# A change to a kernel

A Trainium2 kernel in raw Bass. Each change is traced through the code before it is run; then its result is given, and at the end why.

## The inputs

From the reference program:

~~~python
D_MODEL = 1024
BATCH = 1
SEQ = 256
DEPTH = 1
CHUNK = 64
N_HEADS = 8
HEAD_DIM = 64
ATTN_WIDTH = N_HEADS * HEAD_DIM
N_IDX_HEADS = 4
IDX_DIM = 64
TOPK_MAX = 256
Q_BLOCK = 128
POOL_WINDOWS = (2, 4, 8, 16)
N_POOL_GROUPS = 4
POOL_WIDTH = 512
POOL_GROUP = POOL_WIDTH // N_POOL_GROUPS
N_BRANCHES = 2
PEER_HEADS = 8
PEER_QDIM = 128
PEER_HALF = PEER_QDIM // 2
N_KEYS = 128
N_EXPERTS = N_KEYS * N_KEYS
PEER_TOPK = 16
TOKEN_BLOCK = 128
EPS = 1e-6
IN_SIZES = (ATTN_WIDTH, HEAD_DIM, HEAD_DIM, N_IDX_HEADS * IDX_DIM, IDX_DIM, N_IDX_HEADS, POOL_WIDTH, N_BRANCHES * D_MODEL)
IN_WIDTH = sum(IN_SIZES)
D_RNN = 1344
RNN_BLOCKS = 16
RNN_BLOCK_W = D_RNN // RNN_BLOCKS
RNN_CONV_W = 4
LRU_C = 8.0
N_HEADS_2 = 16
N_KV = 4
GROUP = N_HEADS_2 // N_KV
CMP_LEN = 32
CMP_STRIDE = 16
CMP_HIDDEN = 128
SEL_LEN = 64
N_SELECT = 16
WINDOW = 512
Q_BLOCK_2 = 64
D_FF = 3 * D_MODEL
FFN_CONV_W = 3
NEG = -1e30
FORCE = 1e6
_drawn_inputs = setup_inputs
def setup_inputs(seed=0):
    out = dict(first_inputs(seed))
    for name, value in second_inputs(seed + 1).items():
        if name != "x":
            out[name + "_2"] = value
    return out
def setup_inputs(seed=0):
    import zlib
    import numpy as np
    out = dict(_drawn_inputs(seed))
    spreads = {}
    factors = {'g_norm1': 2.867,
     'g_q': 8.0,
     'g_k': 8.0,
     'g_ik': 4.374,
     'norm1_g_2': 6.183,
     'rg_b_a_2': 25.105,
     'rg_b_x_2': 8.0,
     'q_norm_g_2': 8.0,
     'k_cmp_norm_g_2': 46.894,
     'k_slc_norm_g_2': 8.0,
     'k_win_norm_g_2': 8.0,
     'cmp_pe_k_2': 8.0,
     'cmp_pe_v_2': 22.74,
     'norm2_g_2': 13.347,
     'ffn_conv_b_2': 13.43,
     'rnn_conv_b_2': 3.92}
    for name, (base, spread) in spreads.items():
        noise = np.random.default_rng([zlib.crc32(name.encode()), seed]).standard_normal(out[name].shape)
        drawn = base * np.exp(spread * noise) if base else spread * noise
        out[name] = jnp.asarray(drawn.astype(out[name].dtype))
    for name, factor in factors.items():
        out[name] = (out[name] * factor).astype(out[name].dtype)
    return out
~~~

## The kernel

This version passes the check below. Parts that the changes do not touch are left out, as marked.

~~~python
from contextlib import ExitStack
import numpy as np
import concourse.bass as bass
from concourse import mybir
from concourse.alu_op_type import AluOpType as ALU
ACT = mybir.ActivationFunctionType
F32 = mybir.dt.float32
F32R = mybir.dt.float32r
U32 = mybir.dt.uint32
AX_X = mybir.AxisListType.X
P = 128
S = 256
T = S // P
D = 1024
KC = D // P
NB = 512
# ... lines 17 to 21 left out
HD = 64
MASKED = -1e30
# ... lines 24 to 41 left out
TW = 3 * RW // 2
RT_N = -(-RN // TW)
RG_N = -(-RB // 3)
GATES = 48
H2, KV = 16, 4
KC2, VC2, KS2, VS2, KW2, VW2, MR2, MA2 = 1024, 1280, 1536, 1792, 2048, 2304, 2560, 3584
# ... lines 48 to 91 left out
def build_program(nc, a, out):
    ctx = ExitStack()
    with ctx:
        names = {}
        def sem(name):
            if name not in names:
                names[name] = ctx.enter_context(nc.semaphore(name))
            return names[name]
# ... lines 100 to 125 left out
        PS = ctx.enter_context(nc.psum_tensor("PS", [P, 8, NB], F32))
# ... lines 127 to 148 left out
        Z = take(T, Z1B * NB)
# ... lines 150 to 194 left out
        Z2 = take(T, Z2W)
        C2 = take(704)
        NSG = take(T, 48)
        XN2 = take(T, D)
# ... lines 199 to 205 left out
        GATE_IN = XN2.rearrange("p t d -> p (t d)")[:, 0:2 * S].rearrange("p (k s) -> p k s", k=2)
        M2 = XN2
        N2 = take(T, D)
# ... lines 209 to 218 left out
        trir = onehot[:, 0, 0, 0:P]
        take = carve(at_rt)
        CT2 = take(2, KV + 1, S)
        LB2 = take(3, 2, NB)
        SQ2 = KT2.rearrange("p c s -> p (c s)").rearrange("p (t n) -> p t n", t=T)
        PZ = N2
        PZT = CT2.rearrange("p a g s -> p (a g s)")[:, 0:KC * S].rearrange("p (c s) -> p c s", c=KC)
# ... lines 226 to 230 left out
        XN4 = XN2
# ... lines 232 to 237 left out
        causal = C2[:, 0:512].rearrange("p (t s) -> p t s", t=T)
# ... lines 239 to 263 left out
        def product(pe, out_, stat, mov, start, stop, **kw):
            if not isinstance(stat, Pair):
                return pe.matmul(out_, stat, mov, start=start, stop=stop, **kw)
            (sh, sl), (mh, ml) = tuple(stat), tuple(mov)
            pe.matmul(out_, sh, mh, start=start, stop=False, **kw)
            pe.matmul(out_, sh, ml, start=False, stop=False, **kw)
            return pe.matmul(out_, sl, mh, start=False, stop=stop, **kw)
        hT = Pair((hTh[:, :, :], hTl[:, :, :]))
        TURNS = ("n1", "m1", "n2", "n3", "q2", "c2", "k2", "pz", "m2", "n4")
        def turned_by(tag, n):
            return KC // 2 * TURNS.index(tag) + n
        KEPT = {"m1": KC, "q2": KC, "k2": KC, "c2": 2 * KC, "pz": KC}
        def kept_by(tag, n):
            return sum(KEPT.get(other, 0) for other in TURNS[:TURNS.index(tag)]) + n
# ... lines 278 to 287 left out
        def z_bank(i, t):
            return ((2, 0), (1, 3))[i][t] if i < 2 else 4 + (2 * i + t) % 4
# ... lines 290 to 311 left out
        def units2():
            for t in range(T):
                for hp in range(H2 // 2):
                    g = 2 * hp // (H2 // KV)
                    yield dict(t=t, n=(t + 1) * P, hp=hp,
                               q=[QT2[lo:lo + HD, hp, t * P:(t + 1) * P] for lo in (0, HD)],
                               k=[KT2[lo:lo + HD, g:2 * KV:KV, 0:(t + 1) * P] for lo in (0, HD)],
                               v=[[[Z2[:, j, vo + g * HD:vo + (g + 1) * HD] for j in range(t + 1)]
                                   for vo in (VS2, VW2)]] * 2,
                               out=[PS[lo:lo + HD, 6 + hp // 4, hp % 4 * P:(hp % 4 + 1) * P] for lo in (0, HD)])
        ATTN = {"a1": (list(units1()), 1, LB1, PT1, asm1), "a2": (list(units2()), 2, LB2, PT2, asm2)}
# ... lines 323 to 356 left out
        def _(pe):
# ... lines 358 to 363 left out
            def transposes(tag, src, ready, n_ready, first_half=None):
                pe.wait_ge(sem(ready), first_half or n_ready)
                for c in range(KC):
                    if first_half and c == KC // 2:
                        pe.wait_ge(sem(ready), n_ready)
                    turn(src, c)
# ... lines 370 to 434 left out
            def cmp_values(t):
                for h in range(H2):
                    lo, hp = HD * (h % 2), h // 2
                    pe.matmul(PS[lo:lo + HD, 6 + hp // 4, hp % 4 * P:(hp % 4 + 1) * P], vcmp[lo:lo + HD, :],
                              PZT[lo:lo + HD, hp, t * P:(t + 1) * P], start=(hp % 4 == 0), stop=False,
                              skip_group_check=True)
            def attention(tag):
                units, nb, LB, PT, asm = ATTN[tag]
                n = len(units)
                def logits(u):
# ... lines 445 to 450 left out
                    for e in range(2):
                        if tag == "a1":
                            pe.wait_ge(sem("chosen"), x["t"] + 1)
                            dst, mask = banks[:, e, 0, :], bias1[:, x["t"], 0:x["n"]]
                        else:
                            dst = banks[:, e, :, x["n"] - P:x["n"]]
                            mask = trir.unsqueeze(1).broadcast_to([P, nb, P])
                        last = pe.matmul(dst, identr[:, :], mask, start=False, stop=True, skip_group_check=True)
# ... lines 459 to 470 left out
                def values(u):
                    x = units[u]
                    if tag == "a2" and u == n // 2:
                        pe.wait_ge(sem("attn2_split"), 2)
                        cmp_values(1)
                    pe.wait_ge(sem(f"{tag}_kept_even"), u + 1)
                    pe.wait_ge(sem(f"{tag}_kept_odd"), u + 1)
                    blocks = x["n"] // P
                    for r in range(nb):
                        for j in range(blocks):
                            for e in range(2):
                                i = r * blocks + j
                                last = pe.matmul(x["out"][e], x["v"][e][r][j], PT[:, u % 2, e, i * P:(i + 1) * P],
                                                 start=tag == "a1" and j == 0, stop=tag == "a1" and j == blocks - 1,
# ... lines 485 to 492 stand in the diff
                        values(u - 3)
            pe.wait_ge(sem("small_loaded"), SMALL_ALL)
            norm_transposes("n1", XN1)
            for j in range(4):
                wait_used(pe, f"ada{j}")
                ada(j)
            def z1(i):
                if i >= 2:
# ... lines 501 to 554 left out
            pe.wait_ge(sem("turned_kept"), kept_by("m1", KC))
            def out1(*quarters, done=None):
                token_major("out1", MT1, lambda t, o: 5 + 2 * t, quarters=quarters, bank_done=done)
# ... lines 558 to 563 left out
            out1(2, 3, done="out1_done")
# ... lines 565 to 603 left out
            def gates(g):
# ... lines 605 to 609 left out
                for j in range(4):
                    dst = PS[:, 4 + g % 2, j * P:(j + 1) * P]
                    pe.matmul(dst, rows[:, j, :], high_[:, j, :], start=True, stop=False)
                    last = pe.matmul(dst, rows[:, j, :], rest[:, j, :], start=False, stop=True)
# ... lines 614 to 630 left out
            for c in range(KC):
                last = pe.matmul(PS[:, 2 + c // 4, (c % 4) * P:(c % 4 + 1) * P],
                                 adaT[:, 40 + c:41 + c].broadcast_to([P, P]), ident[:, :], start=True, stop=True)
# ... lines 634 to 656 left out
            norm_transposes("n3", XN2)
# ... lines 658 to 681 left out
            def z2(i):
# ... lines 683 to 686 left out
                if i >= 4:
                    pe.wait_ge(sem("z2_kept"), 2 * (i - 1))
                token_major(f"z{i}", hT, lambda t, o: z_bank(i, t))
# ... lines 690 to 692 left out
            pe.wait_ge(sem("z2_kept"), 2)
            for t in range(T):
                for k in range(2):
                    last = pe.transpose(PS[:, 2, (2 * t + k) * 32:(2 * t + k) * 32 + GATES // 2],
                                        GATE_IN[GATE_ROWS, k, t * P:(t + 1) * P], ident[GATE_ROWS, GATE_ROWS])
            last.then_inc(sem("gates_turned"), 1)
            z2(2)
            z2(3)
            pe.wait_ge(sem("gates_kept"), 3)
            transposes("q2", N2, "n2_filled", 1)
# ... lines 703 to 713 stand in the diff
                kv = q // 2
                wait_loaded(pe, "cmp", q)
                w = slot("cmp", q, P)
                ls = range(q % 2 * CLEN // 4, (q % 2 + 1) * CLEN // 4)
                for l in ls:
                    last = pe.matmul(PS[:, kv, 0:(KV + 1) * NCMP], w[:, l % (CLEN // 4), :],
# ... lines 720 to 726 stand in the diff
                    wait_quarter("ro", n)
                    w = slot("ro", n, D)
                    for t in range(T):
                        for o in range(T):
                            ins = product(pe, PS[:, 4 + 2 * t + o, :], hT[:, n % 8, t * P:(t + 1) * P],
                                          w[:, 0, o * NB:(o + 1) * NB], start=(n == 0), stop=(n == RT_N - 1))
                    free_slot("ro", n, ins)
            pe.wait_ge(sem("z2_kept"), 2 * Z2B)
# ... lines 735 to 743 left out
            pe.wait_ge(sem("kcmp_kept"), 1)
            for t in range(T):
                for h in range(H2):
                    lo, g = HD * (h % 2), h // (H2 // KV)
                    o = (t * H2 // 2 + h // 2) * 16
                    last = pe.matmul(PS[:, 3 * (h % 2), o:o + 16],
                                     QT2[lo:lo + HD, h // 2, t * P:(t + 1) * P],
                                     kcmp[lo:lo + HD, 2, g * 16:(g + 1) * 16], start=True, stop=True)
# ... lines 752 to 760 stand in the diff
                token_major(f"ao{half}", hT, lambda t, o, half=half: 4 + 2 * t + half,
                            bank_done="ao_done" if half else None)
            transposes("m2", M2, "m2_ready", 4, first_half=2)
            for half in range(2):
                token_major(f"oo{half}", hT, lambda t, o, half=half: 4 + 2 * t + half, mixed=(half == 0),
                            bank_done="oo_done" if half else None)
            norm_transposes("n4", XN4)
            for f in range(F_B):
# ... lines 769 to 782 left out
        def _(act):
# ... lines 784 to 789 left out
            def round_quarter(b, r=0):
# ... lines 791 to 793 left out
                act.activation(high[:, b % RING, :], ring[:, b % RING, :],
                               ACT.Copy).then_inc(rounded[b % RING], 1)
# ... lines 796 to 803 left out
            def sumsq(tag, XN, ready=None):
# ... lines 805 to 812 left out
                act.activation(tiny[:, 4:4 + T], tiny[:, 0:T], ACT.Sqrt, scale=1.0 / D,
                               bias=eps[:, 0:1]).then_inc(sem("norm_root"), 1)
                act.wait_ge(sem("norm_inverse"), nth_norm(tag, 1, 1))
                for half in range(2):
                    cs = slice(half * NB, (half + 1) * NB)
                    act.activation(XN[:, 0, cs], X[:, 0, cs], ACT.Copy,
                                   scale=tiny[:, 6:7]).then_inc(sem("norm_scaled_first"), 1)
            def split_high(tag, scale=None):
                for c in range(0, KC, 2):
                    if scale:
                        act.wait_ge(sem("turned"), turned_by(tag, c // 2 + 1))
                        act.activation(hTh[:, c, :], PS[:, c // 2, 0:S], ACT.Identity, scale=scale(c))
                        ins = act.activation(hTh[:, c + 1, :], PS[:, c // 2, S:2 * S], ACT.Identity, scale=scale(c + 1))
                    else:
# ... lines 827 to 833 stand in the diff
                    if scale:
                        kw["scale"] = scale(c)
# ... lines 836 to 842 stand in the diff
                def exps(u):
                    x = units[u]
                    act.wait_ge(sem(f"{tag}_negmax"), u + 1)
                    if u >= 3:
                        act.wait_ge(sem(f"{tag}_turned"), 2 * (u - 2))
                    banks, rows = logit_banks(u, x, nb), pair_rows(LB, u % 3, x, nb)
                    for e in range(2):
                        for r in range(nb):
                            i = nb * e + r
                            act.activation(rows[:, e, r, :], banks[:, e, r, :], ACT.Exp,
                                           bias=asm[:, 0, u % 3, i:i + 1],
                                           accum_out=asm[:, 1, u % 3, i:i + 1]).then_inc(sem(f"{tag}_exp"), 1)
                def kept(u):
                    x = units[u]
                    act.wait_ge(sem(f"{tag}_turned"), 2 * u + 1)
                    if u >= 2:
                        act.wait_ge(sem(f"{tag}_values"), u - 1)
# ... lines 860 to 869 stand in the diff
                act.wait_ge(sem("a2_values"), (t + 1) * H2 // 2)
                for i in range(2):
                    act.activation(hTh[:, 4 * i:4 * i + 4, t * P:(t + 1) * P],
                                   PS[:, 6 + i, :].rearrange("p (c q) -> p c q", c=4),
                                   ACT.Copy).then_inc(sem("attn2_rounded"), 1)
            act.wait_ge(sem("small_loaded"), SMALL_ALL)
            act.wait_ge(sem("eps_set"), 1)
            sumsq("n1", XN1)
            ahead("in0", 0, 1)
            split_high("n1")
            def z1(i):
                wait_product(f"in{i}")
                for t in range(T):
                    act.activation(Z[:, t, i * NB:(i + 1) * NB], PS[:, 4 + (2 * i + t) % 4, :],
                                   ACT.Copy).then_inc(sem("z_kept"), 1)
# ... lines 885 to 890 left out
            def root1(heads, ready, scale, bias):
                act.wait_ge(sem(ready), 1)
                act.activation(st1[:, 1, :].rearrange("p (t h) -> p t h", t=T)[:, :, heads],
                               st1[:, 2, :].rearrange("p (t h) -> p t h", t=T)[:, :, heads], ACT.Sqrt, scale=scale,
# ... lines 895 to 900 left out
            act.activation(NT1[:, 6, :], PS[:, 3, 0:S], ACT.Copy)
            act.activation(NT1[:, 7, :], PS[:, 3, S:2 * S], ACT.Copy, scale=col("gain1", 7)).then_inc(sem("ik1_kept"), 1)
# ... lines 903 to 924 left out
            act.activation(mixT.rearrange("p g s -> p (g s)"), PS[:, 2:4, :].rearrange("p b n -> p (b n)"),
                           ACT.Copy).then_inc(sem("pool_means_kept"), 1)
# ... lines 927 to 929 left out
            for g in range(4):
                act.activation(poolT[:, g, :], PS[:, g // 2, (g % 2) * S:(g % 2 + 1) * S], ACT.Copy,
                               scale=col("spool", g)).then_inc(sem("pool_kept"), 1)
            act.wait_ge(sem("qk1_turned"), 1)
            for c in range(2):
                act.activation(NT1[:, 2 * c:2 * c + 2, :].rearrange("p c s -> p (c s)"), PS[:, c, :], ACT.Copy,
                               scale=col("gain1", 0)).then_inc(sem("qk1_kept"), 1)
# ... lines 937 to 942 left out
            for t in range(T):
                for half in range(2):
                    act.activation(y_pool[:, t, half * NB:(half + 1) * NB], PS[:, 4 + (2 + 2 * t + half) % 4, :],
                                   ACT.Copy).then_inc(sem("y_pool_kept"), 1)
            act.wait_ge(sem("lam_abs"), 1)
            act.activation(sp[0:TW, 1, :], sp[0:TW, 0, :], ACT.Exp, scale=-1.0).then_inc(sem("lam_exp"), 1)
            attention("a1")
            for t in range(T):
                act.wait_ge(sem("a1_values"), (t + 1) * H1 // 2)
                act.activation(OT1[:, :, t * P:(t + 1) * P], PS[:, 6 + t, :].rearrange("p (c q) -> p c q", c=4),
                               ACT.Copy).then_inc(sem("attn1_kept"), 1)
            keep_turned("m1", MT1)
            act.wait_ge(sem("ada_summed"), 8)
            act.activation(adaT[:, 24:40], PS[:, 7, 24:40], ACT.Copy).then_inc(sem("ada_copied"), 1)
            for i in range(2):
                act.wait_ge(sem("ada_summed"), 9 + i)
                act.activation(gate1[:, i * NB:(i + 1) * NB], PS[:, i, :],
                               ACT.Copy).then_inc(sem("gate1_kept"), 1)
# ... lines 961 to 963 left out
            for i in range(2):
                for j in range(2):
                    wait_product(f"pq{i}", 2 * j + 1)
                    act.activation(QTP[:, 4 * i + 2 * j:4 * i + 2 * j + 2, :].rearrange("p c s -> p (c s)"),
                                   PS[:, 4 + 2 * i + j, :], ACT.Copy).then_inc(sem("peer_q_kept"), 1)
            for i in range(8):
                t, q, p = i // 4, i // 2 % 2, i % 2
                act.wait_ge(sem("peer_scored"), i // 2 + 1)
                act.activation(SX[:, t, :, :].rearrange("p (h w) n -> p w h n", w=2)[:, p, 4 * q:4 * q + 4, :],
                               PS[:, i, :].rearrange("p (h n) -> p h n", h=4),
                               ACT.Copy).then_inc(sem("scores_kept"), 1)
# ... lines 975 to 993 left out
            def second_rest(g):
                act.wait_ge(sem("second_ready"), g + 1)
                for j in range(4):
                    ins = act.activation(fours(onehot[:, 2, g % 2, :])[:, j, :], fours(second[:, g % 2, :])[:, j, :],
                                         ACT.Copy, scale=gate_rest[:, 4 * g + j:4 * g + j + 1])
# ... lines 999 to 1016 left out
            for i in range(2):
                act.activation(gate2[:, i * NB:(i + 1) * NB], PS[:, 2 + i, :], ACT.Copy).then_inc(sem("gate2_kept"), 1)
            def round_weights(m, r=0):
                act.activation(hTh[:, m % 4, :], region[:, bass.ds(m * S + r * (4 * S), S)],
                               ACT.Copy).then_inc(sem("weights_rounded"), 1)
# ... lines 1022 to 1034 left out
            sumsq("n3", XN2, "x2_ready")
# ... lines 1036 to 1052 left out
            def decay(n):
                act.activation(decay_at(n), RT[0:TW, n, :], ACT.Exp,
                               scale=sp[0:TW, 6, n:n + 1]).then_inc(sem("decay_exp"), 1)
            def root(n):
                act.wait_ge(sem("decay_exp"), TILE_ORDER.index(n) + 1)
                act.activation(RT[0:TW, n, :], RT[0:TW, n, :], ACT.Tanh,
                               scale=sp[0:TW, 7, n:n + 1]).then_inc(sem("tanh_done"), 1)
            def tiles(b, j):
                return b[0:TW, j, :].rearrange("p b s -> p (b s)")
            for i in range(RT_N):
                wait_product("ry", i)
                act.activation(RGT[0:TW, i, :], PS[0:TW, y_bank(i), 0:S], ACT.Copy).then_inc(sem("r_kept"), 1)
                if i == RT_N - 1:
                    act.activation(GATE_IN[GATE_ROWS, 1, :], PS[GATE_ROWS, y_bank(i), 0:S],
                                   ACT.Copy).then_inc(sem("gates_kept"), 1)
# ... lines 1068 to 1075 left out
                    act.wait_ge(sem("tanh_done"), RT_N)
                    act.wait_ge(sem("xc_used"), 3)
                    act.activation(tiles(XC, ROOT_ORDER[j]), tiles(RT, ROOT_ORDER[j]),
                                   ACT.Sqrt).then_inc(sem("root_tanh"), 1)
            for j in range(3):
                ahead("z0", j)
                act.wait_ge(sem("r_kept"), RT_N)
                act.activation(tiles(RGT, ROOT_ORDER[j]), tiles(RGT, ROOT_ORDER[j]),
                               ACT.Gelu_apprx_tanh).then_inc(sem("rec_gelu"), 1)
# ... lines 1085 to 1092 stand in the diff
                act.wait_ge(sem("z2_kept"), 2 * blocks)
                for t in range(T):
                    act.activation(SQ2[:, t, o:o + n], Z2[:, t, src:src + n], ACT.Square).then_inc(sem("sq2"), 1)
            def root2(heads, ready, scale, bias):
                act.wait_ge(sem(ready), 1)
                act.activation(st2[:, 1, :].rearrange("p (t h) -> p t h", t=T)[:, :, heads],
                               st2[:, 2, :].rearrange("p (t h) -> p t h", t=T)[:, :, heads], ACT.Sqrt, scale=scale,
                               bias=eps[:, bias:bias + 1]).then_inc(sem("qk2_root"), 1)
            squares(0, 0, 1024, 2)
            z2(2)
            act.wait_ge(sem("gates_turned"), 1)
            act.activation(NSG.rearrange("p t (k n) -> p (t k) n", k=2),
                           PS[:, 2, 0:128].rearrange("p (u n) -> p u n", u=4)[:, :, 0:GATES // 2],
                           ACT.Copy).then_inc(sem("gates_kept"), 1)
            ahead("z3", 0)
            root2(slice(0, H2), "q2_summed", 1.0, 1)
            z2(3)
            keep_turned("q2", QT2, lambda c: col("gainq"))
            z2(4)
            squares(0, KS2, 256, 4)
            squares(256, KW2, 256, 5)
            z2(5)
            for c in range(KC // 2):
                act.wait_ge(sem("turned"), turned_by("c2", c // 2 + 1))
                src = PS[:, c // 2, (c % 2) * S:(c % 2 + 1) * S]
                act.activation(CT2[0:HD, c // KV, c % KV, :], src[0:HD, :], ACT.Copy).then_inc(sem("turned_kept"), 1)
                act.activation(CT2[HD:P, c // KV, c % KV, 0:S - 1], src[HD:P, 1:S], ACT.Copy).then_inc(sem("turned_kept"), 1)
# ... lines 1120 to 1125 stand in the diff
            act.wait_ge(sem("z2_kept"), 2 * Z2B)
            for t in range(T):
                act.activation(Z2[:, t, MR2:MR2 + 2 * D], Z2[:, t, MR2:MR2 + 2 * D],
                               ACT.Sigmoid).then_inc(sem("sig2"), 1)
            act.wait_ge(sem("gates_kept"), 3)
            act.activation(NSG[:, :, :], NSG[:, :, :], ACT.Sigmoid).then_inc(sem("gates_kept"), 1)
            wait_product("cmp")
            act.wait_ge(sem("pe_bias"), 1)
            hk = HID[:, 0, 0:HD].rearrange("p (g i) -> p g i", g=KV)[:, :, 0:NCMP]
            act.activation(hk, PS[:, 0, 0:KV * NCMP].rearrange("p (g i) -> p g i", g=KV), ACT.Gelu_apprx_tanh,
                           bias=PEB[:, 0:1]).then_inc(sem("hidden_kept"), 1)
            for dup in range(2):
                hv = HID[:, 1, dup * HD:(dup + 1) * HD].rearrange("p (g i) -> p g i", g=KV)[:, :, 0:NCMP]
                act.activation(hv, PS[:, 1, 0:KV * NCMP].rearrange("p (g i) -> p g i", g=KV), ACT.Gelu_apprx_tanh,
# ... lines 1140 to 1147 left out
            keep_turned("pz", PZT)
            ahead("ao0", 0)
            attention("a2")
# ... lines 1151 to 1154 left out
            for c in range(0, KC, 2):
                act.wait_ge(sem("turned"), turned_by("m2", c // 2 + 1))
                act.activation(hTh[:, c:c + 2, :], PS[:, c // 2, :].rearrange("p (c s) -> p c s", c=2),
                               ACT.Copy).then_inc(sem("mixed_rounded"), 1)
# ... lines 1159 to 1163 left out
            def round_gated(i):
# ... lines 1165 to 1167 left out
                act.activation(tuple(down_slot(i))[0], GV[:, 4 * i:4 * i + 4, :],
                               ACT.Copy).then_inc(sem("gated_rounded"), 1)
# ... lines 1170 to 1187 left out
        def _(dve):
# ... lines 1189 to 1203 left out
            def split_low(tag, scale, shift=None):
                def shifted(c):
                    dve.wait_ge(sem("turned"), turned_by(tag, c // 2 + 1))
                    for i in (c, c + 1):
                        ins = dve.tensor_scalar(normed1[:, i, :], PS[:, c // 2, (i - c) * S:(i - c + 1) * S], scale(i),
                                                shift(i), ALU.mult, ALU.add)
                    ins.then_inc(sem("norm_shifted"), 1)
                if shift:
                    shifted(0)
                for c in range(0, KC, 2):
                    if shift and c + 2 < KC:
# ... lines 1215 to 1217 left out
                    if shift:
                        dve.wait_ge(sem("norm_shifted"), nth_norm(tag, KC // 2, c // 2 + 1))
                        ins = dve.tensor_tensor(hTl[:, c:c + 2, :], normed1[:, c:c + 2, :], high_, ALU.subtract)
                    else:
                        for i in (c, c + 1):
                            ins = dve.scalar_tensor_tensor(hTl[:, i, :], PS[:, c // 2, (i - c) * S:(i - c + 1) * S],
                                                           scale(i), high_[:, i - c, :], ALU.mult, ALU.subtract)
                    ins.then_inc(sem("norm_split"), 1)
            def split_fours(i):
                if i >= 2:
                    wait_used(dve, "ro", 4 * i - 5)
                c = slice(4 * i, min(4 * i + 4, RT_N))
                half = slice(4 * (i % 2), 4 * (i % 2) + c.stop - c.start)
# ... lines 1231 to 1237 stand in the diff
                    if scale and shift:
                        ins = dve.tensor_scalar(dst[:, c, :], src, scale(c), shift(c), ALU.mult, ALU.add)
                    elif scale:
# ... lines 1241 to 1247 stand in the diff
                def largest(u):
                    x = units[u]
                    dve.wait_ge(sem(f"{tag}_logits"), u + 1)
                    dve.tensor_reduce(asm[:, 0, u % 3, :].rearrange("p (e r) -> p e r", e=2), logit_banks(u, x, nb),
                                      AX_X, ALU.max, negate=True).then_inc(sem(f"{tag}_negmax"), 1)
                def norm(u):
                    x = units[u]
                    rows, scale = pair_rows(LB, u % 3, x, nb), asm[:, 2, u % 3, :]
                    dve.wait_ge(sem(f"{tag}_exp"), 2 * nb * (u + 1))
                    link(dve.reciprocal(scale, asm[:, 1, u % 3, :]))
                    if tag == "a2":
                        gate = NSG[:, x["t"], 6 * x["hp"]:6 * x["hp"] + 6].rearrange("p (e r) -> p e r", e=2)[:, :, 1:3]
                        link(dve.tensor_tensor(scale.rearrange("p (e r) -> p e r", e=2),
                                               scale.rearrange("p (e r) -> p e r", e=2), gate, ALU.mult))
                    rows = rows.rearrange("p e r k -> p (e r) k") if x["n"] == S else rows
                    s4 = scale if x["n"] == S else scale.rearrange("p (e r) -> p e r", e=2)
                    ax = 2 if x["n"] == S else 3
                    dve.tensor_tensor(rows, rows, bc(s4, ax, x["n"]), ALU.mult).then_inc(sem(f"{tag}_norm"), 1)
                def kept(u):
# ... lines 1267 to 1272 left out
                for u in range(n + 2):
# ... lines 1274 to 1277 left out
                    if 0 <= u - 2 < n:
                        kept(u - 2)
                    if tag == "a1" and u < n:
                        ada((9, 4)[u // QUARTERS], [u % QUARTERS])
                    if tag == "a2" and u == n // 2 + 2:
# ... lines 1283 to 1289 left out
            def bc(ap, axis, n):
                v = ap.unsqueeze(axis)
                shape = list(v.shape)
                shape[axis] = n
                return v.broadcast_to(shape)
# ... lines 1295 to 1332 left out
            def normed1_heads(heads, root, parts, done):
# ... lines 1334 to 1336 left out
                for t in range(T):
                    for dst, src, h, n, dup in parts:
                        weight = bc(st1[:, 0, 10 * t + h:10 * t + h + n], 2, HD)
                        value = Z[:, t, src:src + n * HD].rearrange("p (h d) -> p h d", h=n)
                        ins = dve.tensor_tensor(N1[:, t, dst:dst + dup * n * HD].rearrange("p (h d) -> p h d", h=dup * n),
                                                value if dup == 1 else value.broadcast_to([P, dup, HD]),
                                                weight if dup == 1 else weight.broadcast_to([P, dup, HD]), ALU.mult)
                ins.then_inc(sem(done), 1)
# ... lines 1345 to 1356 left out
            for t in range(T):
                n = (t + 1) * P
                dve.wait_ge(sem("index_relu"), 2 * (t + 1))
                for h in range(HI):
                    src = PS[:, 2 * t + h % 2, (h // 2) * S:(h // 2) * S + n]
                    weight = Z[:, t, IW1 + h:IW1 + h + 1]
                    if h == 0:
                        link(dve.tensor_scalar(score[:, t, 0:n], src, weight, None, ALU.mult))
                    else:
                        ins = dve.scalar_tensor_tensor(score[:, t, 0:n], src, weight, score[:, t, 0:n],
# ... lines 1367 to 1416 left out
            keep_turned("m1", MT1)
# ... lines 1418 to 1455 left out
            for t in range(T):
                halves = TV[:, t, :, :].rearrange("p (h w) k -> p w h k", w=2)
                link(dve.tensor_tensor(CAND.rearrange("p h (x y) -> p h x y", x=TOPK),
                                       bc(halves[:, 0], 3, TOPK), bc(halves[:, 1], 2, TOPK), ALU.add))
# ... lines 1460 to 1466 left out
            dve.tensor_tensor(BE, BV, BV[:, :, :, 0:1].broadcast_to([P, T, PH, TOPK]),
                              ALU.subtract).then_inc(sem("best_less_max"), 1)
            link(dve.tensor_copy(TI, TI.bitcast(U32)))
            for t in range(T):
                bi = BI[:, t, :, :].bitcast(U32)
                for w in range(2):
# ... lines 1473 to 1479 left out
                    link(dve.tensor_tensor(EQ, bc(AB[:, w, :, :], 3, TOPK),
                                           bc(bc(iota[:, 0:TOPK], 1, TOPK), 1, PH), ALU.is_equal))
                    link(dve.tensor_tensor(EQ, EQ, bc(keys, 2, TOPK), ALU.mult))
# ... lines 1483 to 1486 left out
            dve.tensor_tensor(SLOT[:, 2, :, :].rearrange("p t (h k) -> p (t h) k", h=PH),
                              BE.rearrange("p t h k -> p (t h) k"), bc(gsum[:, 1, :], 2, TOPK),
# ... lines 1489 to 1494 left out
            def rows(g):
                i1, i2, gate = PS[:, 6, 0:S], PS[:, 6, S:2 * S], PS[:, 7, S:2 * S]
                tok = slice(4 * g, 4 * g + 4)
                keys = bc(iota[:, :], 1, 4)
                if g >= 2:
                    dve.wait_ge(sem("gates_placed"), g - 1)
                dve.tensor_tensor(fours(second[:, g % 2, :]), keys, bc(i2[:, tok], 2, P),
                                  ALU.is_equal).then_inc(sem("second_ready"), 1)
                dve.tensor_tensor(fours(onehot[:, 0, g % 2, :]), keys, bc(i1[:, tok], 2, P), ALU.is_equal)
                dve.wait_ge(sem("second_ready"), g + 1)
                dve.tensor_tensor(fours(onehot[:, 1, g % 2, :]), fours(second[:, g % 2, :]), bc(gate[:, tok], 2, P),
# ... lines 1506 to 1552 left out
            scaled("n3", XN2)
# ... lines 1554 to 1599 left out
            for p in (1, 2, 3, 4):
                recurrent_out(pairs[p])
            lengths(slice(RT_N - 1, RT_N))
            recurrent_out(slice(RT_N - 1, RT_N))
            dve.wait_ge(sem("rec_out"), 6)
            sums2, inverse2 = (st2[:, i, :].rearrange("p (t h) -> p t h", t=T) for i in (2, 0))
            roots2 = st2[:, 1, :].rearrange("p (t h) -> p t h", t=T)
            def summed2(heads, done):
                for t in range(T):
# ... lines 1609 to 1624 stand in the diff
            link(dve.reciprocal(inverse2[:, :, 0:H2], roots2[:, :, 0:H2]))
            for t in range(T):
                ins = dve.tensor_tensor(N2[:, t, :].rearrange("p (h d) -> p h d", d=HD),
                                        Z2[:, t, 0:D].rearrange("p (h d) -> p h d", d=HD),
                                        bc(inverse2[:, t, 0:H2], 2, HD), ALU.mult)
            ins.then_inc(sem("n2_filled"), 1)
# ... lines 1631 to 1639 stand in the diff
                dve.tensor_copy(CT2[:, kv, KV, 0:2 * n:2], cols[:, o:o + n])
            dve.wait_ge(sem("sq2"), 3 * T)
            summed2(slice(H2, H2 + 2 * KV), "k2_summed")
            for c in range(KC // 2, KC):
                dve.wait_ge(sem("turned"), turned_by("c2", c // 2 + 1))
                src = PS[:, c // 2, (c % 2) * S:(c % 2 + 1) * S]
                dve.tensor_copy(CT2[0:HD, c // KV, c % KV, :], src[0:HD, :]).then_inc(sem("turned_kept"), 1)
# ... lines 1647 to 1654 stand in the diff
                split_fours(i)
            wait_used(dve, "cmp")
            dve.tensor_copy(PEB[:, :], PS[:, 0:2, KV * NCMP:KV * NCMP + 1].rearrange("p a b -> p (a b)")).then_inc(sem("pe_bias"), 1)
            split_fours(2)
            dve.wait_ge(sem("cmp_made"), 1)
            link(dve.tensor_copy(kcmp[0:HD, 0, 0:HD], PS[0:HD, 0, 128:128 + HD]))
            link(dve.tensor_copy(vcmp, PS[:, 1, 128:128 + HD]))
            link(dve.tensor_tensor(kcmp[0:HD, 0, HD:P], kcmp[0:HD, 0, 0:HD], kcmp[0:HD, 0, 0:HD], ALU.mult))
            link(dve.tensor_reduce(cst[0:HD, 0, 1:2], kcmp[0:HD, 0, HD:P], AX_X, ALU.add))
            dve.tensor_scalar(cst[0:HD, 0, 0:1], cst[0:HD, 0, 1:2], 1.0 / HD, EPS, ALU.mult,
                              ALU.add).then_inc(sem("kcmp_meansq"), 1)
            dve.wait_ge(sem("kcmp_root"), 1)
            link(dve.reciprocal(cst[0:HD, 0, 2:3], cst[0:HD, 1, 0:1]))
            link(dve.tensor_scalar(kcmp[0:HD, 1, 0:HD], kcmp[0:HD, 0, 0:HD], cst[0:HD, 0, 2:3], None, ALU.mult))
            dve.tensor_scalar(kcmp[0:HD, 1, HD:P], kcmp[0:HD, 0, 0:HD], cst[0:HD, 0, 2:3], None,
                              ALU.mult).then_inc(sem("kcmp_normed"), 1)
            dve.wait_ge(sem("kcmp_turned"), 1)
# ... lines 1672 to 1677 stand in the diff
                for e in range(2):
                    p3 = PS[:, 3 * e, t * P:(t + 1) * P].rearrange("p (h i) -> p h i", h=H2 // 2)
                    link(dve.tensor_tensor(l3[:, e:H2:2, :], p3, bc(cneg[:, t, :], 1, H2 // 2), ALU.add))
                link(dve.tensor_reduce(cst[:, 2, t * 16:(t + 1) * 16], l3, AX_X, ALU.max))
                link(dve.tensor_tensor(l3, l3, bc(cst[:, 2, t * 16:(t + 1) * 16], 2, 16), ALU.subtract))
            dve.memset(cst[:, 1, :], 0.0).then_inc(sem("cmp_less_max"), 1)
            dve.wait_ge(sem("turned"), turned_by("k2", KC // 2))
            link(dve.memset(PZ, 0.0))
            dve.wait_ge(sem("cmp_exp"), 1)
            dve.wait_ge(sem("gates_kept"), 4)
            for t in range(T):
                l3 = LC[:, t, :].rearrange("p (h i) -> p h i", h=H2)
# ... lines 1690 to 1693 left out
                link(dve.tensor_tensor(l3, l3, bc(c01[:, t, :], 1, H2), ALU.mult))
                link(dve.tensor_tensor(l3, l3, bc(cst[:, 3, t * 16:(t + 1) * 16], 2, 16), ALU.mult))
                pz = PZ[:, t, :].rearrange("p (h k) -> p h k", h=H2)
                for g in range(KV):
                    link(dve.tensor_copy(pz[:, 4 * g:4 * g + 4, 16 * g:16 * g + 16], l3[:, 4 * g:4 * g + 4, :]))
            dve.memset(cst[:, 1, :], 0.0).then_inc(sem("cmp_probs"), 1)
            wait_used(dve, "ro", RT_N - 1)
            dve.wait_ge(sem("sig2"), T)
            dve.wait_ge(sem("turned"), turned_by("n3", KC // 2))
            for t in range(T):
                for half in range(2):
# ... lines 1705 to 1712 stand in the diff
                for t in range(T):
                    if half and not t:
                        dve.wait_ge(sem("ao_done"), 1)
                    else:
                        wait_used(dve, f"ao{half}")
                    o = half * NB
                    res = PS[:, 4 + 2 * t + half, :]
                    link(dve.tensor_tensor(res, res, Z2[:, t, MA2 + o:MA2 + o + NB], ALU.mult))
                    dve.tensor_tensor(M2[:, t, o:o + NB], M2[:, t, o:o + NB], res,
# ... lines 1722 to 1792 left out
def lay_out(v):
# ... lines 1794 to 1827 left out
    nsa = rnn + H2 * HD + 6 * KV * HD
# ... lines 1829 to 1904 left out
    causal = np.where(np.arange(S)[None] <= q[:, None], 0.0, MASKED).reshape(T, P, S).transpose(1, 0, 2).reshape(P, -1)
# ... lines 1906 to 1908 left out
    consts2 = np.concatenate([causal.astype(f), np.where(ok, 0.0, MASKED).astype(f), ok.astype(f),
# ... lines 1910 to 1926 left out
~~~

## The check

Each version is built for the chip and then run in the instruction-level simulator with its race detector on. The run must end, and the outputs must be finite and agree with the reference within bounds. A version can fail by a data race, a semaphore race, a deadlock, NaN or inf, wrong values, a read of memory that it has not written, or a refusal by the build. The simulator fills memory that was never written with NaN and refuses most reads of bytes that still belong to an earlier tile.

## Change 1, to the kernel above

~~~diff
--- before.py
+++ after.py
@@ -485,8 +485,14 @@
                                                  skip_group_check=True)
                     last.then_inc(sem(f"{tag}_values"), 1)
                 for u in range(n + 3):
+                    if tag == "a2" and u < 2:
+                        kept = (("turned_kept", kept_by("pz", KC // 2)), ("pz_kept_high", KC // 2))[u]
+                        pe.wait_ge(sem(kept[0]), kept[1])
                     if u < n:
                         logits(u)
+                    if tag == "a2" and u == 1:
+                        pe.wait_ge(sem("rec_gated"), 4)
+                        cmp_values(0)
                     if 0 <= u - 2 < n:
                         turn(u - 2)
                     if 0 <= u - 3 < n:
@@ -703,11 +709,11 @@
             z2(4)
             z2(5)
             pe.wait_ge(sem("turned_kept"), kept_by("q2", KC))
-            transposes("c2", N2, "n2_filled", 2)
+            transposes("c2", XN2, "z2_kept", 2 * 3)
             z2(6)
             z2(7)
             pe.wait_ge(sem("turned_kept"), kept_by("c2", 2 * KC))
-            transposes("k2", N2, "n2_filled", 3)
+            transposes("k2", N2, "k2_doubled", 2 * T)
             z2(8)
             pe.wait_ge(sem("turned_kept"), kept_by("k2", KC))
             for q in range(QUARTERS):
@@ -720,7 +726,7 @@
                                      CT2[:, kv, :, 2 * l:2 * l + CSTEP * (NCMP - 1) + 1:CSTEP],
                                      start=(l == 0), stop=(l == CLEN // 2 - 1))
                 free_slot("cmp", q, last)
-            RO_PARTS = (range(0, 3), range(3, 6), range(6, 9), range(9, RT_N))
+            RO_PARTS = (range(0, 3), range(3, 6), range(6, 7), range(7, RT_N))
             def ro(i):
                 for n in RO_PARTS[i]:
                     pe.wait_ge(sem("fours_split"), n // 4 + 1)
@@ -752,9 +758,6 @@
             last.then_inc(sem("cmp_logits"), 1)
             ro(3)
             transposes("pz", PZ, "cmp_probs", 1)
-            pe.wait_ge(sem("turned_kept"), kept_by("pz", KC))
-            pe.wait_ge(sem("rec_gated"), 4)
-            cmp_values(0)
             attention("a2")
             pe.wait_ge(sem("attn2_split"), 4)
             for half in range(2):
@@ -827,7 +830,7 @@
                         act.wait_ge(sem("norm_shifted"), nth_norm(tag, KC // 2, c // 2 + 1))
                         ins = act.activation(hTh[:, c:c + 2, :], normed1[:, c:c + 2, :], ACT.Copy)
                     ins.then_inc(sem("norm_high"), 1)
-            def keep_turned(tag, dst, scale=None, shift=None):
+            def keep_turned(tag, dst, scale=None, shift=None, done="turned_kept"):
                 for c in range(KC // 2):
                     act.wait_ge(sem("turned"), turned_by(tag, c // 2 + 1))
                     kw = {}
@@ -836,7 +839,7 @@
                     if shift:
                         kw["bias"] = shift(c)
                     act.activation(dst[:, c, :], PS[:, c // 2, (c % 2) * S:(c % 2 + 1) * S],
-                                   ACT.Identity if kw else ACT.Copy, **kw).then_inc(sem("turned_kept"), 1)
+                                   ACT.Identity if kw else ACT.Copy, **kw).then_inc(sem(done), 1)
             def attention(tag):
                 units, nb, LB, PT, asm = ATTN[tag]
                 n = len(units)
@@ -860,10 +863,10 @@
                     act.activation(PT[:, u % 2, 0, 0:nb * x["n"]], PS[:, 4, 0:nb * x["n"]],
                                    ACT.Copy).then_inc(sem(f"{tag}_kept_even"), 1)
                 for u in range(n + 2):
+                    if u < n:
+                        exps(u)
                     if 0 <= u - 2 < n:
                         kept(u - 2)
-                    if u < n:
-                        exps(u)
                     if tag == "a2" and u == n // 2 + 2:
                         keep_out2(0)
             def keep_out2(t):
@@ -1085,8 +1088,14 @@
             def z2(i):
                 wait_product(f"z{i}")
                 for t in range(T):
-                    act.activation(Z2[:, t, i * NB:(i + 1) * NB], PS[:, z_bank(i, t), :],
-                                   ACT.Copy).then_inc(sem("z2_kept"), 1)
+                    if i == KC2 // NB:
+                        src = PS[:, z_bank(i, t), :].rearrange("p (g d) -> p g d", d=HD)
+                        act.activation(XN2[:, t, :].rearrange("p (g e d) -> p g e d", e=2, d=HD),
+                                       src.unsqueeze(2).broadcast_to([P, 2 * KV, 2, HD]),
+                                       ACT.Copy).then_inc(sem("z2_kept"), 1)
+                    else:
+                        act.activation(Z2[:, t, i * NB:(i + 1) * NB], PS[:, z_bank(i, t), :],
+                                       ACT.Copy).then_inc(sem("z2_kept"), 1)
             z2(0)
             z2(1)
             def squares(o, src, n, blocks):
@@ -1120,6 +1129,11 @@
             ahead("z6", 0)
             root2(slice(H2, H2 + 2 * KV), "k2_summed", 1.0 / HD, 0)
             z2(6)
+            for w in range(2):
+                for t in range(T):
+                    act.wait_ge(sem("n2_filled"), 1 + 2 * w + t + 1)
+                    both = N2[:, t, w * 512:(w + 1) * 512].rearrange("p (g e d) -> p g e d", g=KV, e=2)
+                    act.activation(both[:, :, 1, :], both[:, :, 0, :], ACT.Copy).then_inc(sem("k2_doubled"), 1)
             z2(7)
             keep_turned("k2", KT2, lambda c: col("gainks"))
             z2(8)
@@ -1231,7 +1245,7 @@
                 link(dve.tensor_copy(hTh[0:TW, half, :], XC[0:TW, c, :]))
                 dve.tensor_tensor(hTl[0:TW, half, :], XC[0:TW, c, :], hTh[0:TW, half, :].bitcast(F32),
                                   ALU.subtract).then_inc(sem("fours_split"), 1)
-            def keep_turned(tag, dst, scale=None, shift=None):
+            def keep_turned(tag, dst, scale=None, shift=None, done="turned_kept"):
                 for c in range(KC // 2, KC):
                     dve.wait_ge(sem("turned"), turned_by(tag, c // 2 + 1))
                     src = PS[:, c // 2, (c % 2) * S:(c % 2 + 1) * S]
@@ -1241,7 +1255,7 @@
                         ins = dve.tensor_scalar(dst[:, c, :], src, scale(c), None, ALU.mult)
                     else:
                         ins = dve.tensor_copy(dst[:, c, :], src)
-                    ins.then_inc(sem("turned_kept"), 1)
+                    ins.then_inc(sem(done), 1)
             def attention(tag):
                 units, nb, LB, PT, asm = ATTN[tag]
                 n = len(units)
@@ -1609,16 +1623,11 @@
                     ins = dve.tensor_reduce(sums2[:, t, heads], SQ2[:, t, 0:(heads.stop - heads.start) * HD].rearrange(
                         "p (h d) -> p h d", d=HD), AX_X, ALU.add)
                 ins.then_inc(sem(done), 1)
-            def doubled2(w, o, weight=None):
+            def normed2(w, o, weight):
                 for t in range(T):
-                    for dup in range(2):
-                        dst = N2[:, t, w * 512:(w + 1) * 512].rearrange("p (g e d) -> p g e d", g=KV, e=2)[:, :, dup, :]
-                        src = Z2[:, t, o:o + 256].rearrange("p (g d) -> p g d", g=KV)
-                        if weight is None:
-                            ins = dve.tensor_copy(dst, src)
-                        else:
-                            ins = dve.tensor_tensor(dst, src, bc(weight[:, t, :], 2, HD), ALU.mult)
-                return ins
+                    dst = N2[:, t, w * 512:(w + 1) * 512].rearrange("p (g e d) -> p g e d", g=KV, e=2)[:, :, 0, :]
+                    dve.tensor_tensor(dst, Z2[:, t, o:o + 256].rearrange("p (g d) -> p g d", g=KV),
+                                      bc(weight[:, t, :], 2, HD), ALU.mult).then_inc(sem("n2_filled"), 1)
             dve.wait_ge(sem("sq2"), T)
             summed2(slice(0, H2), "q2_summed")
             dve.wait_ge(sem("qk2_root"), 1)
@@ -1631,9 +1640,6 @@
             keep_turned("q2", QT2, lambda c: col("gainq"))
             dve.memset(HID[:, :, :], 0.0)
             dve.memset(CT2[:, :, KV, :], 0.0).then_inc(sem("ct2_cleared"), 1)
-            dve.wait_ge(sem("z2_kept"), 2 * 3)
-            doubled2(0, KC2)
-            doubled2(1, VC2).then_inc(sem("n2_filled"), 1)
             dve.wait_ge(sem("ct2_cleared"), 1)
             for kv, name in enumerate(("pek", "pev")):
                 o, n = COL[name]
@@ -1647,8 +1653,8 @@
                 dve.tensor_copy(CT2[HD:P, c // KV, c % KV, 0:S - 1], src[HD:P, 1:S]).then_inc(sem("turned_kept"), 1)
             dve.wait_ge(sem("qk2_root"), 2)
             link(dve.reciprocal(inverse2[:, :, H2:], roots2[:, :, H2:]))
-            doubled2(0, KS2, inverse2[:, :, H2:H2 + KV])
-            doubled2(1, KW2, inverse2[:, :, H2 + KV:]).then_inc(sem("n2_filled"), 1)
+            normed2(0, KS2, inverse2[:, :, H2:H2 + KV])
+            normed2(1, KW2, inverse2[:, :, H2 + KV:])
             keep_turned("k2", KT2, lambda c: col("gainkw"))
             wait_used(dve, f"z{Z2B - 1}")
             for i in range(2):
@@ -1672,6 +1678,7 @@
             dve.tensor_scalar(kcmp[:, 2, 0:HD], PS[:, 2, 0:HD], col("gainkc"), None,
                               ALU.mult).then_inc(sem("kcmp_kept"), 1)
             dve.wait_ge(sem("consts2_loaded"), 16)
+            dve.tensor_copy(trir, causal[:, 0, 0:P])
             dve.wait_ge(sem("cmp_logits"), 1)
             for t in range(T):
                 l3 = LC[:, t, :].rearrange("p (h i) -> p h i", h=H2)
@@ -1705,8 +1712,7 @@
                     o = half * NB
                     dve.tensor_tensor(M2[:, t, o:o + NB], PS[:, 4 + 2 * t + half, :], Z2[:, t, MR2 + o:MR2 + o + NB],
                                       ALU.mult).then_inc(sem("rec_gated"), 1)
-            dve.tensor_copy(trir, causal[:, 0, 0:P])
-            keep_turned("pz", PZT)
+            keep_turned("pz", PZT, done="pz_kept_high")
             attention("a2")
             keep_out2(1)
             for half in range(2):
~~~

### Trace

1. Hunks in order.
 - PE attention: for a2, `u` 0 and 1 gain waits on `turned_kept` and `pz_kept_high`. `rec_gated` and `cmp_values(0)` move to after `logits(1)`.
 - PE: c2 turns `XN2` on `z2_kept` 6. k2 turns `N2` on `k2_doubled` 4.
 - `RO_PARTS`: parts 2 and 3 become (6) and (7 to RT_N-1).
 - PE: three lines before `attention("a2")` go.
 - ACT `keep_turned` gains `done`. The ACT loop runs `exps(u)` before `kept(u-2)`.
 - ACT `z2(2)` writes `XN2` doubled. ACT makes four copies in `N2`.
 - DVE: `keep_turned` gains `done`, `doubled2` becomes `normed2`, the c2 doubling goes, `trir` is copied earlier, and pz counts on `pz_kept_high`.

2. Do the pz counts agree? Before pz, `KEPT` sums m1 8, q2 8, c2 16, k2 8 = 40. PE waits for `kept_by("pz", 4)` = 44. ACT's pz half gives 41 to 44, and DVE now adds only to `pz_kept_high`, up to 4. No DVE increment can stand in for an ACT one, because PE had already waited for all 40. The printed counts close. The Python name `kept` in the PE loop shadows nothing there: PE's helpers are `logits`, `turn` and `values`.

3. PSUM at the start of a2. ACT keeps chunks 0-3 from `PS[:, c // 2, ...]`, banks 0 and 1. DVE keeps chunks 4-7 from banks 2 and 3. `logits(0)` now starts after ACT's half only. Can it touch banks 2 or 3? `logit_banks` is left out. A unit at t=1 holds 2 x 2 x 256 fp32 = 1024 columns, two banks, and bank 4 is the PT staging bank. The split of waits fits units alternating between banks 0-1 and 2-3, but the printed lines do not prove it.
 Banks 4-7 are read by DVE for `rec_gated`. `cmp_values(0)` writes banks 6 and 7 after `rec_gated` 4. The first `turn(0)` is at u=2, later still on PE. `cmp_values(0)` reads all of `PZT`; its ACT half is waited for at u=0 and its DVE half at u=1. The first `values` is at u=3, after `cmp_values(0)` has set its starts, so the accumulation order in banks 6 and 7 is kept.

4. Does the ACT reorder deadlock? Iteration 0 runs `exps(0)`, iteration 2 `exps(2), kept(0)`, iteration 3 `exps(3), kept(1)`. `exps(3)` waits `turned` 2, the turn of unit 0, issued by PE at iteration 2. PE reaches `logits(3)` after `turn(0)`, with no `values` before it. At iteration 8, `logits(8)` follows PE's `values(4)`, which needs `kept(4)` from ACT iteration 6. So `exps(8)` ahead of `kept(6)` is not needed by anything earlier. At u=10 `exps(10), kept(8), keep_out2(0)` waits for `a2_values` 8, given by `values(7)` in PE iteration 10. PE's wait for `attn2_split` comes before `values(8)`, iteration 11. At u=16 and 17 only `kept(14)` and `kept(15)` remain. The LB reuse guard, `turned` 2*(u-2), is unchanged. For a1 the same order holds. No cycle appears in the printed waits.

5. `z2(2)`: `KC2 // NB` = 2. The source is bank 4 or 5 as [P, 8, 64] with a zero-step repeat; the destination is [P, 8, 2, 64], 1024 words. Chunk g lies at 128g + 64e; for w=1 it starts at 512, the same layout that `doubled2` gave. A PSUM source and a fp32 SBUF destination are legal for ScalarE. Does anyone still read `Z2[:, :, 1024:1536]`? Printed reads are 0:D, `KS2`, `KW2`, `VS2`, `VW2`, `MR2` and `MA2`; none touches it.

6. `GATE_IN` is the first 512 words of `XN2`. ACT writes `XN2` in `z2(2)` before its own wait on `gates_turned`. Is that a race with the gate transposes? PE issues those transposes before the `z2(2)` matmuls, and ACT waits `wait_product("z2")`. The Trainium skill, on the TensorE, states that matmuls start and complete in program order, so the transposes have finished reading. This closes. `n3` turns of `XN2` are older still. c2's wait, `z2_kept` 6, covers i = 0, 1, 2 with two increments each. `M2` (the same bytes) is written after the last ro product is used, later on PE than c2. Apart from `XN4`, other overlays of `XN2` may be in lines left out.

7. The earlier c2 also waited for DVE through `n2_filled` 2. What is lost? c2 still waits for `turned_kept` q2 in full, whose DVE half follows `rec_out` 6, so the old RT bytes under `CT2` are dead. The memset of `CT2[:, :, KV, :]` touches row KV, and c2 writes rows 0-3. PE's cmp reads come after the k2 keeps, later on DVE. Closed.

8. k2. `n2_filled` is 1 after q2; `normed2` adds four, giving 2 to 5. ACT waits 1+2w+t+1 = 2, 3, 4, 5, in the order DVE writes (w0t0, w0t1, w1t0, w1t1). ACT reads e=0 and writes e=1, disjoint halves of 64. PE waits for `k2_doubled` 4. The q2 turns of `N2` were seen by ACT through `turned`. `SQ2` shares bytes with `KT2`: ACT's k2 keep follows `n2_filled` 5, which follows `summed2` on DVE. The ACT wait cannot cycle: DVE needs only `sq2` 6, c2 turned and `qk2_root` 2, all issued before `z2(6)`. PE's `z2(7)` may need ACT, but DVE's `normed2` does not need `z2(7)`.

9. `RO_PARTS`: RT_N is 11 (1344 / 126 rounded up). Parts are 0-2, 3-5, 6, 7-10: each n once, in order. `split_fours(2)` waits for ro 3, still in part 1. n=6 needs `fours_split` 2, n=8 needs 3. Part 2 therefore needs less than before. Whether ACT must round a late ro quarter before the cmp chain is in omitted lines; nothing printed makes a cycle.

10. `trir` now is written after `consts2_loaded`. Its readers in `logits(0)` are behind `cmp_probs`, a later DVE increment after linked work, so the write is ordered first. The bytes are `onehot[:, 0, 0, 0:P]`. The attention buffers must already be clear of them; whether `LC` or another short-lived buffer shares them is in lines left out.

11. No printed line gives a fault. The riskiest new access is ACT's write of `XN2` over `GATE_IN`, closed by `wait_product` on a later PE product. Next come `logits(0)` beside DVE's reads of banks 2-3 and the early `trir` copy, both resting on omitted layout. The forecast is a pass, with a data race as the main alternative.

Verdict before the run: it passes the check (chance of passing: 77 in 100).

### Result

The version passed the check.

## Why change 1 passed

A near version failed with a semaphore race:

~~~text
SemaphoreRace: PE (I-5326) waits for semaphore $150 turned_kept >= 44, which can be met by Activation (I-9094) (incremented it to 41), Activation (I-9096) (incremented it to 42), Activation (I-9098) (incremented it to 43), Activation (I-9100) (incremented it to 44) and also by Activation (I-9094) (incremented it to 41), Activation (I-9096) (incremented it to 42), DVE (I-11755) (incremented it to 45), DVE (I-11757) (incremented it to 46): on hardware the wait may pass after either.
~~~

From that version to this one (the hunks that bear on the fault; 5 others are left out):

~~~diff
--- before.py
+++ after.py
@@ -487,5 +487,6 @@
                 for u in range(n + 3):
                     if tag == "a2" and u < 2:
-                        pe.wait_ge(sem("turned_kept"), kept_by("pz", (u + 1) * KC // 2))
+                        kept = (("turned_kept", kept_by("pz", KC // 2)), ("pz_kept_high", KC // 2))[u]
+                        pe.wait_ge(sem(kept[0]), kept[1])
                     if u < n:
                         logits(u)
@@ -1245,5 +1246,5 @@
                 dve.tensor_tensor(hTl[0:TW, half, :], XC[0:TW, c, :], hTh[0:TW, half, :].bitcast(F32),
                                   ALU.subtract).then_inc(sem("fours_split"), 1)
-            def keep_turned(tag, dst, scale=None, shift=None):
+            def keep_turned(tag, dst, scale=None, shift=None, done="turned_kept"):
                 for c in range(KC // 2, KC):
                     dve.wait_ge(sem("turned"), turned_by(tag, c // 2 + 1))
@@ -1255,5 +1256,5 @@
                     else:
                         ins = dve.tensor_copy(dst[:, c, :], src)
-                    ins.then_inc(sem("turned_kept"), 1)
+                    ins.then_inc(sem(done), 1)
             def attention(tag):
                 units, nb, LB, PT, asm = ATTN[tag]
@@ -1711,6 +1713,5 @@
                     dve.tensor_tensor(M2[:, t, o:o + NB], PS[:, 4 + 2 * t + half, :], Z2[:, t, MR2 + o:MR2 + o + NB],
                                       ALU.mult).then_inc(sem("rec_gated"), 1)
-            dve.tensor_copy(trir, causal[:, 0, 0:P])
-            keep_turned("pz", PZT)
+            keep_turned("pz", PZT, done="pz_kept_high")
             attention("a2")
             keep_out2(1)
~~~

The change could most easily break where PE starts `attention("a2")` after only half of the pz keeps. `kept_by("pz", 0)` is 40: m1 8, q2 8, c2 16, k2 8. Each engine keeps four chunks, ACT from banks 0 and 1, DVE from banks 2 and 3.

The near version waited for `kept_by("pz", (u + 1) * KC // 2)`, which is 44 at u=0, while both engines incremented `turned_kept`. Its message names this: 44 is met by four ACT increments (I-9094 to I-9100), or by two of ACT and DVE's I-11755 and I-11757. In the second case two ACT keeps may still be outstanding when `logits(0)` starts.

Here `keep_turned("pz", PZT, done="pz_kept_high")` gives the DVE half its own semaphore, so 44 can come only from ACT. PE waits for `pz_kept_high` 4 at u=1, before `logits(1)` and `cmp_values(0)`. The old kernel waited for all 48, a total that no subset can meet.

The rule, from the message: a threshold must not be reachable with an increment that the wait does not count, unless that increment is ordered after the wait or after the increments that the wait counts.

The near version also copied `trir` after `rec_gated`, just before the DVE keeps, though `logits(0)` reads it. A race there is likely but not run. The copy now precedes `cmp_probs`, for which PE waits.

The trace in hindsight. Step 2 decided it: after 40, "No DVE increment can stand in for an ACT one", exactly what the near version lacked. Step 10 closed the second ordering, `trir` before `cmp_probs`. Recounted: `turned_kept` 41 to 44, `k2_doubled` 4, `n2_filled` 2 to 5, `a2_values` 8 from `values(7)` in iteration 10, `split_fours(2)` behind ro 3. One detail of step 3 is false: `cmp_values(0)` does not read all of `PZT`, but columns 0 to `P` of all eight chunks; since ACT and DVE keep four chunks each, it still needs both waits. Step 3 rested on the omitted `logit_banks`, step 6 on other overlays of `XN2`, step 9 on an omitted constant for RT_N and on ring order, step 10 on buffers sharing bytes with `trir`. The pass settles these doubts in the simulator; it shows nothing about the chip.

To carry over. When a full-count wait on a semaphore that two engines increment is split into a partial one, check whether another mix of their increments reaches the threshold, and whether writes that the full wait used to cover, such as the `trir` copy, are still ordered before their readers.
